# A change to a kernel

A Trainium2 kernel in Tile for eight cores. Each change is traced through the code before it is run; then its result is given, and at the end why.

## The reference

~~~python
import jax, jax.numpy as jnp
from jax import lax
import numpy as np
D_MODEL = 1024
BATCH = 1
SEQ = 2048
DEPTH = 1
HEAD_DIM = 64
N_Q_HEADS = 8
N_KV_HEADS = 2
GROUP = N_Q_HEADS // N_KV_HEADS
ATTN_WIDTH = N_Q_HEADS * HEAD_DIM
KV_WIDTH = N_KV_HEADS * HEAD_DIM
WINDOW = 128
BLOCK = 128
ROT_DIM = HEAD_DIM // 4
ROPE_THETA = 500000.0
CONV_WIDTH = D_MODEL - ATTN_WIDTH
CONV_K = 3
MIX_WIDTH = ATTN_WIDTH + CONV_WIDTH
IN_SPLITS = [ATTN_WIDTH, KV_WIDTH, KV_WIDTH, ATTN_WIDTH,
             CONV_WIDTH, CONV_WIDTH, CONV_WIDTH, CONV_WIDTH]
IN_WIDTH = sum(IN_SPLITS)
EPS = 1e-5
kernel_name = "hybrid_swa_sink_shortconv_block"
def rms_norm(x, g):
    xf = x.astype(jnp.float32)
    y = xf * lax.rsqrt(jnp.mean(xf * xf, axis=-1, keepdims=True) + EPS)
    return (y * g.astype(jnp.float32)).astype(x.dtype)
def partial_rope(t, pos):
    half = ROT_DIM // 2
    inv_freq = ROPE_THETA ** (-jnp.arange(0, ROT_DIM, 2, dtype=jnp.float32) / ROT_DIM)
    ang = pos.astype(jnp.float32)[:, None] * inv_freq[None, :]
    cos = jnp.cos(ang)[None, :, None, :]
    sin = jnp.sin(ang)[None, :, None, :]
    rot = t[..., :ROT_DIM].astype(jnp.float32)
    x1, x2 = rot[..., :half], rot[..., half:]
    r = jnp.concatenate([x1 * cos - x2 * sin, x2 * cos + x1 * sin], axis=-1)
    return jnp.concatenate([r.astype(t.dtype), t[..., ROT_DIM:]], axis=-1)
def sliding_window_sink_attention(q, k, v, sinks):
    B, S, _, D = q.shape
    nb = S // BLOCK
    qb = q.reshape(B, nb, BLOCK, N_KV_HEADS, GROUP, D)
    kb = k.reshape(B, nb, BLOCK, N_KV_HEADS, D)
    vb = v.reshape(B, nb, BLOCK, N_KV_HEADS, D)
    pad = ((0, 0), (1, 0), (0, 0), (0, 0), (0, 0))
    kk = jnp.concatenate([jnp.pad(kb, pad)[:, :-1], kb], axis=2)
    vv = jnp.concatenate([jnp.pad(vb, pad)[:, :-1], vb], axis=2)
    scale = 1.0 / np.sqrt(D)
    s = jnp.einsum('bnqkgd,bnskd->bnkgqs', qb, kk,
                   preferred_element_type=jnp.float32) * scale
    qi = jnp.arange(BLOCK)[:, None]
    kj = jnp.arange(2 * BLOCK)[None, :]
    delta = qi + BLOCK - kj
    band = (delta >= 0) & (delta < WINDOW)
    valid = (jnp.arange(nb)[:, None] * BLOCK + kj - BLOCK) >= 0
    mask = (band[None] & valid[:, None, :])[None, :, None, None]
    s = jnp.where(mask, s, -jnp.inf)
    sink = sinks.astype(jnp.float32).reshape(N_KV_HEADS, GROUP)[None, None, :, :, None, None]
    m = jnp.maximum(jnp.max(s, axis=-1, keepdims=True), sink)
    p = jnp.exp(s - m)
    denom = jnp.sum(p, axis=-1, keepdims=True) + jnp.exp(sink - m)
    prob = (p / denom).astype(v.dtype)
    o = jnp.einsum('bnkgqs,bnskd->bnqkgd', prob, vv,
                   preferred_element_type=jnp.float32)
    return o.reshape(B, S, N_Q_HEADS * D).astype(q.dtype)
def causal_short_conv(u, w):
    S = u.shape[1]
    up = jnp.pad(u, ((0, 0), (CONV_K - 1, 0), (0, 0)))
    y = w[0] * up[:, 0:S]
    for j in range(1, CONV_K):
        y = y + w[j] * up[:, j:j + S]
    return y
def setup_float32(seed: int = 0) -> dict:
    key = jax.random.key(0)
    ks = jax.random.split(key, 8)
    f32 = jnp.float32
    x = jax.random.normal(ks[0], (BATCH, SEQ, D_MODEL), f32)
    norm_g = 1.0 + 0.02 * jax.random.normal(ks[1], (D_MODEL,), f32)
    w_in = jax.random.normal(ks[2], (D_MODEL, IN_WIDTH), f32) * D_MODEL ** -0.5
    sinks = 0.5 * jax.random.normal(ks[3], (N_Q_HEADS,), f32)
    conv_w = jax.random.normal(ks[4], (CONV_K, CONV_WIDTH), f32) * CONV_K ** -0.5
    w_out = jax.random.normal(ks[5], (MIX_WIDTH, D_MODEL), f32) * MIX_WIDTH ** -0.5
    final_g = 1.0 + 0.02 * jax.random.normal(ks[6], (D_MODEL,), f32)
    return {"x": x, "norm_g": norm_g, "w_in": w_in, "sinks": sinks,
            "conv_w": conv_w, "w_out": w_out, "final_g": final_g}
def reference_float32(x, norm_g, w_in, sinks, conv_w, w_out, final_g):
    B, S, _ = x.shape
    pos = jnp.arange(S, dtype=jnp.int32)
    h = x
    for _ in range(DEPTH):
        xn = rms_norm(h, norm_g)
        proj = jnp.einsum('bsd,de->bse', xn, w_in)
        offs = list(np.cumsum(IN_SPLITS)[:-1])
        q, k, v, g_attn, b_gate, c_gate, h_in, g_conv = jnp.split(proj, offs, axis=-1)
        q = partial_rope(q.reshape(B, S, N_Q_HEADS, HEAD_DIM), pos)
        k = partial_rope(k.reshape(B, S, N_KV_HEADS, HEAD_DIM), pos)
        v = v.reshape(B, S, N_KV_HEADS, HEAD_DIM)
        attn = sliding_window_sink_attention(q, k, v, sinks)
        y_attn = attn * jax.nn.silu(g_attn)
        y_conv = b_gate * causal_short_conv(c_gate * h_in, conv_w)
        y_conv = y_conv * jax.nn.silu(g_conv)
        mix = jnp.concatenate([y_attn, y_conv], axis=-1)
        h = h + jnp.einsum('bse,ed->bsd', mix, w_out)
    return rms_norm(h, final_g)
_drawn_inputs = setup_float32
def setup_float32(seed=0):
    import zlib
    import numpy as np
    out = dict(_drawn_inputs(seed))
    spreads = {}
    factors = {'norm_g': 3.397, 'sinks': 64.0, 'final_g': 7.503}
    for name, (base, spread) in spreads.items():
        noise = np.random.default_rng([zlib.crc32(name.encode()), seed]).standard_normal(out[name].shape)
        drawn = base * np.exp(spread * noise) if base else spread * noise
        out[name] = __import__('jax').numpy.asarray(drawn.astype(out[name].dtype))
    for name, factor in factors.items():
        out[name] = (out[name] * factor).astype(out[name].dtype)
    return out
def setup_inputs():
    return {k: jnp.asarray(v).astype(jnp.bfloat16) for k, v in setup_float32(0).items()}
def reference(**inputs):
    out = reference_float32(**{k: v.astype(jnp.float32) for k, v in inputs.items()})
    return jax.tree.map(lambda v: v.astype(jnp.bfloat16), out)
~~~

## The kernel

This version passes the check below.

~~~python
import numpy as np
import ml_dtypes
from contextlib import ExitStack
from concourse import bass, mybir
from concourse.libnrt import PhysicalAddress, logical_to_physical_core_id
from concourse.replica_groups import get_dma_mask_from_physical
BF = mybir.dt.bfloat16
F32 = mybir.dt.float32
ALU = mybir.AluOpType
ACT = mybir.ActivationFunctionType
ET = mybir.EngineType
SEQ, D, NCORE = 2048, 1024, 8
TOK = SEQ // NCORE
KC = D // 128
QC, KCOL, VC, GA, BG, CG, HI, GC = 0, 512, 640, 768, 1280, 1792, 2304, 2816
EPS = 1e-5
NEG = -1e30
def input_shard_spec():
    return {"x": (None, ("core_a", "core_b", "hbm"), None)}
def _tables():
    freq = 500000.0 ** (-np.arange(0, 16, 2, dtype=np.float32) / 16.0)
    rope = np.zeros((NCORE, 128, 2, TOK), np.float32)
    mask = np.zeros((NCORE, 128, 2, 256), np.float32)
    flag = np.ones((NCORE, 128, 1), np.float32)
    flag[0] = 0.0
    qi = np.arange(128)[:, None]
    kj = np.arange(256)[None, :]
    band = (kj > qi) & (kj <= qi + 128)
    for c in range(NCORE):
        pos = (c * TOK + np.arange(TOK)).astype(np.float32)
        ang = pos[None, :] * freq[:, None].astype(np.float32)
        rope[c, :, 0, :] = 1.0
        for h in range(2):
            rope[c, h * 64 : h * 64 + 8, 0] = np.cos(ang)
            rope[c, h * 64 + 8 : h * 64 + 16, 0] = np.cos(ang)
            rope[c, h * 64 : h * 64 + 8, 1] = -np.sin(ang)
            rope[c, h * 64 + 8 : h * 64 + 16, 1] = np.sin(ang)
        for t in range(2):
            ok = band & ((kj >= 128) if (c == 0 and t == 0) else True)
            mask[c, :, t, :] = np.where(ok, 0.0, NEG)
    pairs = np.zeros((128, 2, 128), np.float32)
    for i, n in enumerate((64, 32)):
        pairs[:, i, :] = np.arange(128)[:, None] % n == np.arange(128)[None, :] % n
    sel = np.zeros((16, 4, 128), np.float32)
    for j in range(4):
        for p in range(128):
            h = 2 * j + p // 64
            sel[h, j, p] = sel[8 + h, j, p] = 0.5
    return rope, mask, flag, pairs, sel
def _phys(rank_base, rank):
    return logical_to_physical_core_id(rank_base + rank)
def _route(arm, dst_rank, engines=16):
    base = arm.logical - arm.logical % 8
    dst = _phys(base, dst_rank)
    mask = get_dma_mask_from_physical(int(arm) % 128, dst)
    bits = [b for b in range(16) if mask >> b & 1][:engines]
    pa = PhysicalAddress.from_phys(dst, node_id=arm.node_id_4)
    return dict(pid=pa.pnc, routing_id=pa.rid, dma_engine_mask=sum(1 << b for b in bits))
def _sent_by(arm, src_rank):
    base = arm.logical - arm.logical % 8
    full = bin(get_dma_mask_from_physical(_phys(base, src_rank), int(arm) % 128)).count("1")
    return min(full, 8) if src_rank in FAR else full
NEAR, FAR = (0, 1, 2, 3), (4, 5, 6, 7)
def kernel(tc, ins, outs):
    nc = tc.nc
    x, w_in, w_out = ins["x"], ins["w_in"], ins["w_out"]
    norm_g, sinks, conv_w, final_g = ins["norm_g"], ins["sinks"], ins["conv_w"], ins["final_g"]
    xr = x.rearrange("o s d -> (o s) d")
    outr = outs[0].rearrange("o s d -> (o s) d")
    bf = ml_dtypes.bfloat16
    rope_np, mask_np, flag_np, pair_np, sel_np = _tables()
    rope_d = nc.inline_tensor(rope_np.astype(bf), name="ropetab")
    mask_d = nc.inline_tensor(mask_np.astype(bf), name="masktab")
    flag_d = nc.inline_tensor(flag_np, name="flagtab")
    pair_d = nc.inline_tensor(pair_np, name="pairtab")
    sel_d = nc.inline_tensor(sel_np.astype(bf), name="seltab")
    with ExitStack() as st:
        cst = st.enter_context(tc.tile_pool(name="cst", bufs=1))
        wk = st.enter_context(tc.tile_pool(name="wk", bufs=2))
        ps = st.enter_context(tc.tile_pool(name="ps", bufs=8, space=bass.MemoryType.PSUM))
        def bank(dt=F32):
            return ps.tile([128, 512 if dt == F32 else 1024], dt, name="bank", tag="bank")
        recv = [cst.tile([128, NCORE, D], BF, name=f"recv{t}") for t in range(2)]
        HB = cst.tile([128, 3, 128], BF, name="HB")
        UH = cst.tile([128, 4, 2], BF, name="UH")
        cc = st.enter_context(
            tc.collective(
                replica_groups=[list(range(8))],
                shared_outs=[recv[1][:], recv[0][:], HB[:], UH[:]],
                sems=14,
            )
        )
        S_KV, S_U = cc.sems[0], cc.sems[1]
        S_NEAR, S_FAR = cc.sems[2:8], cc.sems[8:14]
        ident = cst.tile([128, 128], BF, name="ident")
        nc.gpsimd.memset(ident[:], 1.0)
        nc.gpsimd.affine_select(
            out=ident[:], in_=ident[:], compare_op=ALU.is_equal, fill=0.0, base=0, pattern=[[-1, 128]],
            channel_multiplier=1,
        )
        pid = nc.gpsimd.partition_id()
        xs = [cst.tile([128, D], BF, name=f"x{t}") for t in range(2)]
        small = cst.tile([8, 128], BF, name="small")
        smallw = cst.tile([12, 128], BF, name="smallw")
        nc.scalar.dma_start(out=small[:], in_=norm_g.rearrange("(k p) -> k p", p=128))
        nc.sync.dma_start(out=xs[1][:], in_=xr[128:256, :])
        nc.sync.dma_start(out=xs[0][:], in_=xr[0:128, :])
        win = cst.tile([128, KC, 3328], BF, name="win")
        wv = w_in.rearrange("(k p) c -> p k c", p=128)
        flight = []
        def paced(i, depth):
            if len(flight) >= depth:
                tc.add_manual_dep(
                    i.ins, flight[-depth].ins.name,
                    mybir.DependencyInfo(mybir.DependencyClass.Sync, mybir.DependencyReason.DATA),
                    reason="pace",
                )
            flight.append(i)
        def load_w(c0, n, depth=3):
            paced(nc.sync.dma_start(out=win[:, :, c0 : c0 + n], in_=wv[:, :, c0 : c0 + n]), depth)
        load_w(KCOL, 256)
        rope = cst.tile([128, 2, TOK], BF, name="rope")
        nc.gpsimd.dma_start(out=rope[:], in_=rope_d[bass.ds(pid, 1)].rearrange("c p a f -> (c p) a f"))
        mask = cst.tile([128, 2, 256], BF, name="mask")
        nc.gpsimd.dma_start(out=mask[:], in_=mask_d[bass.ds(pid, 1)].rearrange("c p a f -> (c p) a f"))
        flag = cst.tile([128, 1], F32, name="flag")
        nc.gpsimd.dma_start(out=flag[:], in_=flag_d[bass.ds(pid, 1), :, :].rearrange("c p f -> (c p) f"))
        load_w(QC, 256)
        load_w(QC + 256, 256)
        load_w(GA, 256)
        snk = cst.tile([128, 8], BF, name="snk")
        nc.sync.dma_start(out=snk[:], in_=sinks.rearrange("(o h) -> o h", o=1).partition_broadcast(128))
        nc.sync.dma_start(out=smallw[:], in_=conv_w.rearrange("j (t p) -> (j t) p", p=128))
        load_w(GA + 256, 256)
        for half in range(2):
            for base in (CG, HI):
                load_w(base + 256 * half, 256)
        sel = cst.tile([16, 4, 128], BF, name="sel")
        nc.sync.dma_start(out=sel[:], in_=sel_d[:, :, :])
        for half in range(2):
            for base in (GC, BG):
                load_w(base + 256 * half, 256)
        gfin2 = cst.tile([128, 512], BF, name="gfin2")
        gfin4 = cst.tile([128, 256], BF, name="gfin4")
        pairm = cst.tile([128, 2, 128], F32, name="pairm")
        wout = cst.tile([128, KC, D], BF, name="wout")
        for hf in range(4):
            paced(nc.sync.dma_start(
                out=wout[:, 2 * hf : 2 * hf + 2, :],
                in_=w_out[256 * hf : 256 * hf + 256, :].rearrange("(t p) c -> p t c", p=128),
            ), 4)
        gf = final_g.rearrange("(o h) -> o h", o=1)
        for n, g in ((2, gfin2), (4, gfin4)):
            w, p = D // n, 128 // n
            for c in range(n):
                nc.sync.dma_start(out=g[c * p : c * p + p, :], in_=gf[:, c * w : c * w + w].partition_broadcast(p))
        nc.sync.dma_start(out=pairm[:], in_=pair_d[:, :, :])
        xres = [cst.tile([128, 512], BF, name=f"xres{i}") for i in range(2)]
        for i in range(2):
            for c in range(2):
                nc.sync.dma_start(
                    out=xres[i][c * 64 : c * 64 + 64, :],
                    in_=xr[128 + 64 * i : 192 + 64 * i, c * 512 : c * 512 + 512],
                )
        mhalf = cst.tile([128, 1], F32, name="mhalf")
        nc.gpsimd.memset(mhalf[:], -0.5)
        epsc = cst.tile([128, 1], F32, name="epsc")
        nc.gpsimd.memset(epsc[:], EPS)
        warm = cst.tile([128, 512], BF, name="warm")
        nc.vector.memset(warm[:], 0.0)
        ones = cst.tile([128, 128], F32, name="ones")
        nc.vector.memset(ones[:], 1.0)
        tiny = cst.tile([128, 1], F32, name="tiny")
        mixT = cst.tile([128, KC, TOK], BF, name="mixT")
        xgT = cst.tile([128, 2, KC, 128], BF, name="xgT")
        xnT = cst.tile([128, KC, TOK], BF, name="xnT")
        KV = cst.tile([128, 2, 3, 128], BF, name="KV")
        qT = cst.tile([128, 4, TOK], BF, name="qT")
        sg = cst.tile([128, 4, TOK], BF, name="sg")
        U = cst.tile([128, 4, 2 + TOK], BF, name="U")
        Y = cst.tile([128, 4, TOK], BF, name="Y")
        us = cst.tile([128, 4, 2], BF, name="us")
        pcol = cst.tile([128, 8], F32, name="pcol")
        wtap = cst.tile([128, 2, 12], BF, name="wtap")
        nsnk = cst.tile([128, 8], F32, name="nsnk")
        psnk = cst.tile([128, 8], F32, name="psnk")
        msq = cst.tile([128, 2], F32, name="msq")
        rin = cst.tile([128, 2], F32, name="rin")
        nrin = cst.tile([128, 2], F32, name="nrin")
        rb = cst.tile([128, TOK], F32, name="rb")
        st.enter_context(tc.manual_schedule(engines={ET.PE, ET.DVE, ET.Activation}))
        def dummy(n):
            for _ in range(n):
                wb = bank()
                nc.tensor.matmul(wb[:], lhsT=warm[:, 0:128], rhs=warm[:], start=True, stop=True)
        nc.scalar.activation(tiny[:], ones[:, 0:1], ACT.Exp)
        dummy(5)
        tp0 = bank(BF)
        nc.tensor.transpose(tp0[:, 0:8], small[:], ident[0:8, 0:8])
        nc.vector.tensor_copy(pcol[:, 0:8], tp0[:, 0:8])
        SPLIT = {1: 8, 0: 5}
        tps = {}
        for t in (1, 0):
            for a, b in ((0, SPLIT[t]), (SPLIT[t], KC)):
                if a < b:
                    tp = tps[t, a] = bank(BF)
                    for k in range(a, b):
                        nc.tensor.transpose(
                            tp[:, (k - a) * 128 : (k - a + 1) * 128], xs[t][:, k * 128 : (k + 1) * 128], ident[:]
                        )
        dummy(2)
        for t in (1, 0):
            junk = wk.tile([128, D], BF, name="junk", tag="junk", bufs=2)
            nc.scalar.activation(junk[:], xs[t][:], ACT.Square, scale=1.0 / 32, accum_out=msq[:, t : t + 1])
            nc.gpsimd.tensor_tensor(msq[:, t : t + 1], msq[:, t : t + 1], epsc[:], ALU.add)
            nc.gpsimd.tensor_tensor(rin[:, t : t + 1], msq[:, t : t + 1], mhalf[:], ALU.pow)
        for t in (1, 0):
            nd = SPLIT[t]
            nc.vector.tensor_tensor(
                xgT[:, t, 0:nd],
                tps[t, 0][:, 0 : nd * 128].rearrange("p (k c) -> p k c", k=nd),
                pcol[:].unsqueeze(2)[:, 0:nd].to_broadcast([128, nd, 128]),
                ALU.mult,
            )
            for k in range(nd, KC):
                nc.scalar.activation(
                    xgT[:, t, k], tps[t, nd][:, (k - nd) * 128 : (k - nd + 1) * 128], ACT.Copy,
                    scale=pcol[:, k : k + 1],
                )
        def proj(o, c0, t0, t1):
            for k in range(KC):
                nc.tensor.matmul(
                    o, lhsT=win[:, k, c0 : c0 + 128], rhs=xnT[:, k, t0:t1], start=(k == 0), stop=(k == KC - 1)
                )
        def proj_raw(o, c0, t):
            for k in range(KC):
                nc.tensor.matmul(
                    o, lhsT=win[:, k, c0 : c0 + 128], rhs=xgT[:, t, k], start=(k == 0), stop=(k == KC - 1)
                )
        shuf = [(i ^ 8) if i < 16 else i for i in range(32)]
        def rotate(raw, nj, t0, t1):
            n = nj * (t1 - t0)
            sh = wk.tile([128, 512], BF, name="sh", tag="sh", bufs=2)
            nc.vector.stream_shuffle(sh[:, 0:n], raw[:, 0:n], shuf)
            v = lambda a: a[:, 0:n].rearrange("p (j t) -> p j t", j=nj)
            tb = lambda i: rope[:, i : i + 1, t0:t1].to_broadcast([128, nj, t1 - t0])
            nc.vector.tensor_tensor(v(sh), v(sh), tb(1), ALU.mult)
            nc.vector.tensor_tensor(v(raw), v(raw), tb(0), ALU.mult)
            return sh
        def raw_tile():
            return wk.tile([128, 512], BF, name="raw", tag="raw", bufs=2)
        kp, vp, rp = bank(), bank(), bank()
        dgs = {}
        for t in (1, 0):
            dg = wk.tile([128, 128], F32, name="dg")
            nc.scalar.activation(dg[:], ident[:], ACT.Copy, scale=rin[:, t : t + 1])
            dgs[t] = dg
        for t in (1, 0):
            proj_raw(kp[:, t * 128 : (t + 1) * 128], KCOL, t)
            for k in range(KC):
                nc.tensor.matmul(
                    vp[:, t * 128 : (t + 1) * 128],
                    lhsT=xgT[:, t, k],
                    rhs=win[:, k, VC : VC + 128],
                    start=(k == 0),
                    stop=(k == KC - 1),
                )
        for t in (1, 0):
            nc.tensor.matmul(rp[:, t * 128 : (t + 1) * 128], lhsT=ones[:], rhs=dgs[t][:], start=True, stop=True)
        nc.scalar.copy(rb[:], rp[:, 0:TOK])
        for t in (1, 0):
            nc.scalar.activation(
                KV[:, t, 2, :], vp[:, t * 128 : (t + 1) * 128], ACT.Copy, scale=rin[:, t : t + 1]
            )
        def scale_x(eng, a, b):
            eng.tensor_tensor(
                xnT[:, a:b, :].rearrange("p k (t c) -> p k t c", t=2),
                xgT[:, :, a:b].rearrange("p t k c -> p k t c"),
                rb[:].rearrange("p (t c) -> p t c", t=2).unsqueeze(1).to_broadcast([128, b - a, 2, 128]),
                ALU.mult,
            )
        qp = {1: bank(), 0: bank()}
        for j in range(0, 4, 2):
            for t in (1, 0):
                for jj in (j, j + 1):
                    proj_raw(qp[t][:, jj * 128 : (jj + 1) * 128], QC + jj * 128, t)
        qraw = {}
        for t in (1, 0):
            qraw[t] = raw_tile()
            nc.scalar.activation(qraw[t][:], qp[t][:], ACT.Copy, scale=0.125)
        def query_rope(t):
            sh = rotate(qraw[t], 4, t * 128, t * 128 + 128)
            v = lambda a: a[:].rearrange("p (j t) -> p j t", j=4)
            nc.vector.tensor_tensor(qT[:, :, t * 128 : t * 128 + 128], v(qraw[t]), v(sh), ALU.add)
        raw = wk.tile([128, TOK], BF, name="kraw")
        nc.vector.tensor_tensor(raw[:], kp[:, 0:TOK], rb[:], ALU.mult)
        scale_x(nc.gpsimd, 5, 8)
        sh = rotate(raw, 1, 0, TOK)
        for z in range(2):
            p = slice(z * 64, z * 64 + 64)
            nc.vector.tensor_tensor(
                KV[p, :, z, :],
                raw[p, 0:TOK].rearrange("p (t c) -> p t c", t=2),
                sh[p, 0:TOK].rearrange("p (t c) -> p t c", t=2),
                ALU.add,
            )
        scale_x(nc.vector, 0, 3)
        scale_x(nc.vector, 3, 5)
        for z in range(2):
            p, o = slice(z * 64, z * 64 + 64), slice(64 - z * 64, 128 - z * 64)
            nc.vector.tensor_copy(KV[o, :, z, :], KV[p, :, z, :])
        for arm in tc.SwitchCoreId([ET.Pool]):
            cc.remote_dma(HB[:], KV[:, 1], remote_sem=S_KV, **_route(arm, (arm.logical + 1) % 8, 8))
        cc.wait_inc(S_KV, 8, acquire=[HB[:]])
        nc.gpsimd.tensor_scalar(nrin[:], rin[:], -1.0, None, ALU.mult)
        query_rope(1)
        tpw = bank(BF)
        nc.tensor.transpose(tpw[:, 0:12], smallw[:], ident[0:12, 0:12])
        nc.vector.tensor_scalar(wtap[:, 1], tpw[:, 0:12], 0.5, None, ALU.mult)
        nc.vector.tensor_copy(wtap[:, 0], tpw[:, 0:12])
        nc.vector.tensor_scalar(nsnk[:], snk[:], -1.0, None, ALU.mult)
        nc.vector.tensor_copy(psnk[:], snk[:])
        query_rope(0)
        gp = {1: bank(), 0: bank()}
        def gate_mm(j):
            for t in (1, 0):
                for jj in (j, j + 1):
                    proj(gp[t][:, jj * 128 : (jj + 1) * 128], GA + jj * 128, t * 128, t * 128 + 128)
        gth = {}
        def gate_tanh(t):
            gth[t] = wk.tile([128, 512], BF, name="th", tag="th", bufs=2)
            nc.scalar.activation(gth[t][:], gp[t][:], ACT.Tanh, scale=0.5)
        def gate_attn(t):
            v = lambda a: a[:].rearrange("p (j t) -> p j t", j=4)
            nc.vector.scalar_tensor_tensor(
                sg[:, :, t * 128 : t * 128 + 128], v(gth[t]), 1.0, v(gp[t]), ALU.add, ALU.mult
            )
        class Att:
            pass
        att = []
        for t in range(2):
            a = Att()
            a.sb = {}
            a.PT = {}
            a.rmax = cst.tile([128, 8], F32, name=f"rmax{t}")
            a.nm = cst.tile([128, 8], F32, name=f"nm{t}")
            a.es = cst.tile([128, 8], F32, name=f"es{t}")
            a.den = cst.tile([128, 8], F32, name=f"den{t}")
            a.rden = cst.tile([128, 8], F32, name=f"rden{t}")
            a.rr = cst.tile([128, 16], BF, name=f"rr{t}")
            a.rT = cst.tile([16, 128], BF, name=f"rT{t}")
            a.sm = cst.tile([128, 8, 256], F32, name=f"sm{t}")
            a.P = cst.tile([128, 8, 256], BF, name=f"P{t}")
            a.PT = cst.tile([128, 2, 2, 4, 128], BF, name=f"PT{t}")
            a.sgb = cst.tile([128, 4, 128], BF, name=f"sgb{t}")
            att.append(a)
        def scores_mm(t, g):
            sb = att[t].sb[g] = [bank() for z in range(2)]
            for i in range(2):
                for z in range(2):
                    p = slice(z * 64, z * 64 + 64)
                    q = qT[p, 2 * g + i, t * 128 : (t + 1) * 128]
                    o = sb[z][:, i * 256 : i * 256 + 256]
                    if t == 1:
                        nc.tensor.matmul(
                            o.rearrange("p (b s) -> p b s", b=2), lhsT=q, rhs=KV[p, :, g, :], start=True, stop=True
                        )
                    else:
                        nc.tensor.matmul(o[:, 0:128], lhsT=q, rhs=HB[p, g, :], start=True, stop=True)
                        nc.tensor.matmul(o[:, 128:256], lhsT=q, rhs=KV[p, 0, g, :], start=True, stop=True)
        def scores_max(t, g):
            a = att[t]
            for z in range(2):
                for i in range(2):
                    h = 4 * g + 2 * i + z
                    nc.vector.tensor_tensor_reduce(
                        out=a.sm[:, h, :],
                        in0=a.sb[g][z][:, i * 256 : i * 256 + 256],
                        in1=mask[:, t, :],
                        scale=1.0,
                        scalar=NEG,
                        op0=ALU.add,
                        op1=ALU.max,
                        accum_out=a.rmax[:, h : h + 1],
                    )
            hs = slice(4 * g, 4 * g + 4)
            nc.vector.scalar_tensor_tensor(
                a.nm[:, hs], a.rmax[:, hs], nrin[:, t : t + 1], nsnk[:, hs], ALU.mult, ALU.min
            )
            nc.vector.tensor_tensor(a.es[:, hs], a.nm[:, hs], psnk[:, hs], ALU.add)
        def scores_exp(t, g, js=range(4)):
            a = att[t]
            for j in js:
                h = 4 * g + j
                nc.scalar.activation(
                    a.P[:, h, :], a.sm[:, h, :], ACT.Exp, bias=a.nm[:, h : h + 1], scale=rin[:, t : t + 1],
                    accum_out=a.den[:, h : h + 1],
                )
            if g == 1 and js[-1] == 3:
                nc.scalar.activation(a.es[:], a.es[:], ACT.Exp)
        def denom(t):
            a = att[t]
            nc.vector.tensor_tensor(a.den[:], a.den[:], a.es[:], ALU.add)
            nc.vector.reciprocal(a.rden[:], a.den[:])
            nc.vector.tensor_copy(a.rr[:, 0:8], a.rden[:])
            nc.vector.tensor_tensor(a.rr[:, 8:16], a.rden[:], a.rr[:, 0:8], ALU.subtract)
        def denom_T(t):
            a = att[t]
            tp = bank()
            nc.tensor.matmul(tp[0:16, 0:128], lhsT=a.rr[:], rhs=ident[:], start=True, stop=True)
            nc.scalar.copy(a.rT[:], tp[0:16, 0:128])
        def denom_gate(t):
            a = att[t]
            bc = bank()
            for j in range(4):
                nc.tensor.matmul(
                    bc[:, j * 128 : (j + 1) * 128], lhsT=sel[:, j, :], rhs=a.rT[:], start=True, stop=True
                )
            nc.vector.tensor_tensor(
                a.sgb[:], sg[:, :, t * 128 : (t + 1) * 128], bc[:].rearrange("p (j q) -> p j q", j=4), ALU.mult
            )
        def probs_T(t, g):
            a = att[t]
            tp = bank(BF)
            for b in range(2):
                for j in range(4):
                    o = (b * 4 + j) * 128
                    nc.tensor.transpose(tp[:, o : o + 128], a.P[:, g * 4 + j, b * 128 : (b + 1) * 128], ident[:])
            nc.scalar.copy(a.PT[:, g], tp[:].rearrange("p (b j q) -> p b j q", b=2, j=4))
        def attend(t):
            a = att[t]
            op = bank()
            for g in range(2):
                for b in range(2):
                    for z in range(2):
                        v = HB[:, 2, g * 64 : g * 64 + 64] if t + b == 0 else KV[:, t + b - 1, 2, g * 64 : g * 64 + 64]
                        nc.tensor.matmul(
                            op[z * 64 : z * 64 + 64, g * 256 : g * 256 + 256],
                            lhsT=v,
                            rhs=a.PT[:, g, b].rearrange("p (i z) q -> p z i q", z=2)[:, z],
                            start=(b == 0),
                            stop=(b == 1),
                        )
            nc.vector.tensor_tensor(
                mixT[:, 0:4, t * 128 : (t + 1) * 128], op[:].rearrange("p (j q) -> p j q", j=4), a.sgb[:], ALU.mult
            )
        SPAN = [(0, 126), (126, 256)]
        def conv_in(e, t, n=1):
            t0, t1 = SPAN[t]
            w = t1 - t0
            cp = bank()
            for a, base in ((0, CG), (1, HI)):
                for i in range(n):
                    o = (a * n + i) * w
                    proj(cp[:, o : o + w], base + (e + i) * 128, t0, t1)
            v = cp[:, 0 : 2 * n * w].rearrange("p (a i c) -> p a i c", a=2, i=n)
            cs = wk.tile([128, n, w], BF, name="cs", tag=f"cs{t}", bufs=4 // n)
            nc.scalar.copy(cs[:], v[:, 0])
            def mul():
                nc.vector.tensor_tensor(U[:, e : e + n, 2 + t0 : 2 + t1], v[:, 1], cs[:], ALU.mult)
            return mul
        Y1 = cst.tile([128, 4, 128], BF, name="Y1")
        Y2 = cst.tile([128, 4, 128], BF, name="Y2")
        def tap(t, j, n):
            return wtap[:, t, 4 * j : 4 * j + 4].unsqueeze(2).to_broadcast([128, 4, n])
        def conv_taps01(t):
            a, b = (128, 256) if t else (2, 128)
            nc.gpsimd.tensor_tensor(Y[:, :, a:b], U[:, :, a:b], tap(t, 0, b - a), ALU.mult)
            nc.gpsimd.tensor_tensor(Y1[:, :, 0 : b - a], U[:, :, a + 1 : b + 1], tap(t, 1, b - a), ALU.mult)
        def conv_tap2(t):
            a, b = (128, 256) if t else (2, 128)
            nc.vector.tensor_tensor(Y2[:, :, 0 : b - a], U[:, :, a + 2 : b + 2], tap(t, 2, b - a), ALU.mult)
            nc.vector.tensor_tensor(Y[:, :, a:b], Y[:, :, a:b], Y1[:, :, 0 : b - a], ALU.add)
            nc.vector.tensor_tensor(Y[:, :, a:b], Y[:, :, a:b], Y2[:, :, 0 : b - a], ALU.add)
        def conv_edge():
            nc.gpsimd.tensor_scalar(U[:, :, 0:2], UH[:], flag[:], None, ALU.mult)
            acc = wk.tile([128, 4, 2], F32, name="acc")
            tmp = wk.tile([128, 4, 2], F32, name="tmp")
            w = lambda j: tap(0, j, 2)
            nc.gpsimd.tensor_tensor(acc[:], U[:, :, 0:2], w(0), ALU.mult)
            nc.gpsimd.tensor_tensor(tmp[:], U[:, :, 1:3], w(1), ALU.mult)
            nc.gpsimd.tensor_tensor(acc[:], acc[:], tmp[:], ALU.add)
            nc.gpsimd.tensor_tensor(tmp[:], U[:, :, 2:4], w(2), ALU.mult)
            nc.gpsimd.tensor_tensor(Y[:, :, 0:2], acc[:], tmp[:], ALU.add)
        def conv_gate(es, t0, t1, mid=None):
            n, m = t1 - t0, len(es)
            gc, gb = bank(), bank()
            view = lambda a: a[:, 0 : m * n].rearrange("p (i c) -> p i c", i=m)
            r = None
            for i, e in enumerate(es):
                proj(gc[:, i * n : i * n + n], GC + e * 128, t0, t1)
                if mid and i == max(m - 2, 0):
                    r = mid()
            sc = wk.tile([128, m, n], BF, name="sc", tag="sc", bufs=2)
            if t0 < 128:
                nc.scalar.activation(sc[:], view(gc), ACT.Silu)
                silu = None
            else:
                th = wk.tile([128, m, n], BF, name="thc", tag="thc", bufs=2)
                nc.scalar.activation(th[:], view(gc), ACT.Tanh, scale=0.5)
                def silu():
                    nc.vector.scalar_tensor_tensor(sc[:], th[:], 1.0, view(gc), ALU.add, ALU.mult)
            def taps():
                nc.vector.tensor_tensor(sc[:], sc[:], Y[:, es[0] : es[-1] + 1, t0:t1], ALU.mult)
            def last(mid=None):
                r = None
                for i, e in enumerate(es):
                    proj(gb[:, i * n : i * n + n], BG + e * 128, t0, t1)
                    if mid and i == 0:
                        r = mid()
                for a, b in ((0, n),) if t0 != 64 else ((0, n // 2), (n // 2, n)):
                    nc.vector.tensor_tensor(
                        mixT[:, 4 + es[0] : 5 + es[-1], t0 + a : t0 + b], view(gb)[:, :, a:b], sc[:, :, a:b], ALU.mult
                    )
                return r
            return silu, taps, last, r
        PIECES = [(128, 64, 2), (192, 64, 2), (0, 64, 2), (64, 32, 4), (96, 32, 4)]
        PARTS = [(0, 0, 64), (1, 0, 64), (2, 0, 32), (2, 32, 32), (3, 0, 32), (4, 0, 32)]
        def landing(i, ranks):
            p, a, m = PARTS[i]
            t0 = PIECES[p][0] + a
            return recv[t0 // 128][t0 % 128 : t0 % 128 + m, ranks, :]
        def rows(i):
            p, a, m = PARTS[i]
            t0 = PIECES[p][0] + a
            return outr.rearrange("(r p) d -> p r d", p=TOK)[t0 : t0 + m]
        def exchange(*sends):
            for arm in tc.SwitchCoreId([ET.Pool]):
                rank = arm.logical % 8
                for i, y in sends if rank else ():
                    p, a, m = PARTS[i]
                    n, w = PIECES[p][1:]
                    sem = S_NEAR[i] if rank in NEAR else S_FAR[i]
                    r = _route(arm, 0, 16 if rank in NEAR else 8)
                    pieces = []
                    for c in range(w):
                        cols = slice(c * D // w, (c + 1) * D // w)
                        dst = bass.Dst(
                            landing(i, rank)[:, cols], rid=r["routing_id"], pnc=r["pid"], write_sem=sem.sem
                        )
                        pieces.append(([y[c * n + a : c * n + a + m, :]], [dst]))
                    cc.remote_dma_fused(
                        [bass.RemoteDMATransfer(dma_engine_mask=r["dma_engine_mask"], pieces=pieces)]
                    )
        def store(i):
            for arm in tc.SwitchCoreId([ET.Pool, ET.SP]):
                if arm.logical % 8 == 0:
                    for ranks, sem in ((NEAR, S_NEAR[i]), (FAR, S_FAR[i])):
                        sl = slice(ranks[0], ranks[-1] + 1)
                        cc.wait_entry_barrier(synchronizes=[])
                        cc.wait_inc(sem, sum(_sent_by(arm, r) for r in ranks if r), acquire=[landing(i, sl)])
                        nc.sync.dma_start(out=rows(i)[:, sl, :], in_=landing(i, sl))
        def output_mm(i, ob, k0, k1):
            t0, n, w = PIECES[i]
            f = D // w
            for k in range(k0, k1):
                for c in range(w):
                    cols = slice(c * f, c * f + f)
                    if k < 0:
                        l, rh = ident[:, t0 % 128 : t0 % 128 + n], xs[t0 // 128][:, cols]
                    else:
                        l, rh = mixT[:, k, t0 : t0 + n], wout[:, k, cols]
                    nc.tensor.matmul(
                        ob[c * n : c * n + n, 0:f], lhsT=l, rhs=rh, start=(k == (0 if i < 2 else -1)), stop=(k == KC - 1)
                    )
        def output_sq(i, ob):
            f = D // PIECES[i][2]
            if i < 2:
                h = wk.tile([128, 512], F32, name="h", tag="h", bufs=2)
                nc.vector.tensor_tensor(h[:], ob[:], xres[i][:], ALU.add)
                ob = h
            jk = wk.tile([128, 512], BF, name="junk3", tag="junk", bufs=2)
            s = wk.tile([128, 1], F32, name="s")
            nc.scalar.activation(jk[:, 0:f], ob[:, 0:f], ACT.Square, scale=1.0 / 32, accum_out=s[:])
            return ob, s
        def output(i):
            ob = bank()
            output_mm(i, ob, 0 if i < 2 else -1, KC)
            return output_sq(i, ob)
        def output_rms(i, ob, s):
            pb = bank()
            nc.tensor.matmul(pb[:, 0:1], lhsT=pairm[:, PIECES[i][2] // 4, :], rhs=s[:], start=True, stop=True)
            ms = wk.tile([128, 1], F32, name="ms")
            nc.vector.tensor_scalar(ms[:], pb[:, 0:1], EPS, None, ALU.add)
            r = wk.tile([128, 1], F32, name="rout")
            nc.gpsimd.tensor_tensor(r[:], ms[:], mhalf[:], ALU.pow)
            return r
        def output_std(i, ob, s):
            pb = bank()
            nc.tensor.matmul(pb[:, 0:1], lhsT=pairm[:, PIECES[i][2] // 4, :], rhs=s[:], start=True, stop=True)
            r = wk.tile([128, 1], F32, name="std")
            nc.scalar.activation(r[:], pb[:, 0:1], ACT.Sqrt, bias=epsc[:])
            nc.vector.reciprocal(r[:], r[:])
            return r
        def output_y(i, ob, r):
            w = PIECES[i][2]
            y = cst.tile([128, D // w], BF, name=f"y{i}")
            nc.vector.scalar_tensor_tensor(
                y[:], ob[:, 0 : D // w], r[:], (gfin2 if w == 2 else gfin4)[:], ALU.mult, ALU.mult
            )
            return y
        def own_rows(i, y, copy, groups=None):
            p, a, m = PARTS[i]
            n, w = PIECES[p][1:]
            f = D // w
            for c in groups or range(w):
                copy(landing(i, 0)[:, c * f : c * f + f], y[c * n + a : c * n + a + m, :])
        gate_mm(0)
        scores_mm(1, 0)
        scores_mm(1, 1)
        gate_mm(2)
        scores_max(1, 0)
        gate_tanh(1)
        scores_exp(1, 0)
        gate_tanh(0)
        u0, u1 = conv_in(0, 1), conv_in(1, 1)
        gate_attn(1)
        scores_max(1, 1)
        gate_attn(0)
        scores_exp(1, 1)
        u0()
        u1()
        v01 = conv_in(0, 0, 2)
        scores_mm(0, 0)
        scores_mm(0, 1)
        scores_max(0, 0)
        v01()
        u2, u3 = conv_in(2, 1), conv_in(3, 1)
        u2()
        u3()
        nc.vector.tensor_copy(us[:], U[:, :, TOK : TOK + 2])
        conv_taps01(1)
        probs_T(1, 0)
        probs_T(1, 1)
        for arm in tc.SwitchCoreId([ET.Pool]):
            cc.remote_dma(UH[:], us[:], remote_sem=S_U, **_route(arm, (arm.logical + 1) % 8, 8))
        cc.wait_inc(S_U, 8, acquire=[UH[:]])
        denom(1)
        scores_max(0, 1)
        g01 = conv_gate((0, 1), 128, 256, lambda: (denom_T(1), scores_exp(0, 0, (0, 1))))
        scores_exp(0, 0, (2, 3))
        conv_tap2(1)
        g01[0]()
        g01[1]()
        g01[2]()
        scores_exp(0, 1, (0, 1))
        denom_gate(1)
        g23 = conv_gate((2, 3), 128, 256)
        scores_exp(0, 1, (2, 3))
        attend(1)
        g23[0]()
        g23[1]()
        g23[2]()
        v23 = conv_in(2, 0, 2)
        denom(0)
        v23()
        conv_taps01(0)
        conv_edge()
        probs_T(0, 0)
        probs_T(0, 1)
        denom_T(0)
        conv_tap2(0)
        o0 = output(0)
        nc.scalar.activation(tiny[:], ones[:, 0:1], ACT.Silu)
        denom_gate(0)
        attend(0)
        b1 = bank()
        output_mm(1, b1, 0, 4)
        r0 = output_rms(0, *o0)
        y0 = output_y(0, o0[0], r0)
        exchange((0, y0))
        output_mm(1, b1, 4, KC)
        o1 = output_sq(1, b1)
        own_rows(0, y0, nc.vector.tensor_copy)
        store(0)
        ga = conv_gate((0, 1, 2, 3), 0, 64)
        ga[1]()
        r1 = ga[2](lambda: output_rms(1, *o1))
        y1 = output_y(1, o1[0], r1)
        exchange((1, y1))
        own_rows(1, y1, nc.vector.tensor_copy)
        store(1)
        o2 = output(2)
        gb = conv_gate((0, 1, 2, 3), 64, 128, lambda: output_rms(2, *o2))
        y2 = output_y(2, o2[0], gb[3])
        exchange((2, y2), (3, y2))
        gb[1]()
        gb[2]()
        for i in (2, 3):
            own_rows(i, y2, nc.vector.tensor_copy)
            store(i)
        nc.scalar.activation(tiny[:], ones[:, 0:1], ACT.Sqrt)
        b3, b4 = bank(), bank()
        output_mm(3, b3, -1, 4)
        output_mm(4, b4, -1, 1)
        output_mm(3, b3, 4, KC)
        o3 = output_sq(3, b3)
        output_mm(4, b4, 1, 6)
        r3 = output_std(3, *o3)
        output_mm(4, b4, 6, KC)
        o4 = output_sq(4, b4)
        y3 = output_y(3, o3[0], r3)
        own_rows(4, y3, nc.vector.tensor_copy, (1, 2))
        own_rows(4, y3, nc.scalar.copy, (0,))
        r4 = output_std(4, *o4)
        y4 = output_y(4, o4[0], r4)
        exchange((4, y3), (5, y4))
        own_rows(4, y3, nc.gpsimd.tensor_copy, (3,))
        store(4)
        own_rows(5, y4, nc.scalar.copy, (0,))
        own_rows(5, y4, nc.vector.tensor_copy, (1, 2))
        own_rows(5, y4, nc.gpsimd.tensor_copy, (3,))
        store(5)
~~~

## The check

Each version is built for the chip and then run in the instruction-level simulator with its race detector on. The run must end, and the outputs must be finite and agree with the reference within bounds. A version can fail by a data race, a semaphore race, a deadlock, NaN or inf, wrong values, a read of memory that it has not written, or a refusal by the build. The simulator fills memory that was never written with NaN and refuses most reads of bytes that still belong to an earlier tile. Tile gives a tile its slot at its first write; tiles of one tag take their slots in the order in which the code first writes them, while other ready work may be reordered; a deadlock over slots is found when the kernel is built.

## Change 1, to the kernel above

~~~diff
--- before.py
+++ after.py
@@ -99,9 +99,12 @@
             channel_multiplier=1,
         )
         pid = nc.gpsimd.partition_id()
+        sel = cst.tile([128, 4, 128], BF, name="sel")
+        rrs = cst.tile([128, 2, 128], BF, name="rrs")
         xs = [cst.tile([128, D], BF, name=f"x{t}") for t in range(2)]
         small = cst.tile([8, 128], BF, name="small")
-        smallw = cst.tile([12, 128], BF, name="smallw")
+        smallw = cst.tile([128, 128], BF, name="smallw")
+        nc.gpsimd.memset(smallw[:], 0.0)
         nc.scalar.dma_start(out=small[:], in_=norm_g.rearrange("(k p) -> k p", p=128))
         nc.sync.dma_start(out=xs[1][:], in_=xr[128:256, :])
         nc.sync.dma_start(out=xs[0][:], in_=xr[0:128, :])
@@ -130,13 +133,12 @@
         load_w(GA, 256)
         snk = cst.tile([128, 8], BF, name="snk")
         nc.sync.dma_start(out=snk[:], in_=sinks.rearrange("(o h) -> o h", o=1).partition_broadcast(128))
-        nc.sync.dma_start(out=smallw[:], in_=conv_w.rearrange("j (t p) -> (j t) p", p=128))
+        nc.sync.dma_start(out=smallw[0:12, :], in_=conv_w.rearrange("j (t p) -> (j t) p", p=128))
         load_w(GA + 256, 256)
         for half in range(2):
             for base in (CG, HI):
                 load_w(base + 256 * half, 256)
-        sel = cst.tile([16, 4, 128], BF, name="sel")
-        nc.sync.dma_start(out=sel[:], in_=sel_d[:, :, :])
+        nc.sync.dma_start(out=sel[0:16], in_=sel_d[:, :, :])
         for half in range(2):
             for base in (GC, BG):
                 load_w(base + 256 * half, 256)
@@ -162,13 +164,15 @@
                     out=xres[i][c * 64 : c * 64 + 64, :],
                     in_=xr[128 + 64 * i : 192 + 64 * i, c * 512 : c * 512 + 512],
                 )
+        warm = cst.tile([128, 512], BF, name="warm")
+        nc.vector.memset(warm[:], 0.0)
         mhalf = cst.tile([128, 1], F32, name="mhalf")
         nc.gpsimd.memset(mhalf[:], -0.5)
+        nc.gpsimd.memset(sel[:], 0.0)
+        nc.gpsimd.memset(rrs[:], 0.0)
         epsc = cst.tile([128, 1], F32, name="epsc")
         nc.gpsimd.memset(epsc[:], EPS)
-        warm = cst.tile([128, 512], BF, name="warm")
-        nc.vector.memset(warm[:], 0.0)
-        ones = cst.tile([128, 128], F32, name="ones")
+        ones = cst.tile([128, 128], BF, name="ones")
         nc.vector.memset(ones[:], 1.0)
         tiny = cst.tile([128, 1], F32, name="tiny")
         mixT = cst.tile([128, KC, TOK], BF, name="mixT")
@@ -250,11 +254,12 @@
         def raw_tile():
             return wk.tile([128, 512], BF, name="raw", tag="raw", bufs=2)
         kp, vp, rp = bank(), bank(), bank()
-        dgs = {}
+        dg = cst.tile([128, 2, 2, 128], BF, name="dg")
         for t in (1, 0):
-            dg = wk.tile([128, 128], F32, name="dg")
-            nc.scalar.activation(dg[:], ident[:], ACT.Copy, scale=rin[:, t : t + 1])
-            dgs[t] = dg
+            nc.vector.tensor_scalar(dg[:, 0, t], ident[:], rin[:, t : t + 1], None, ALU.mult)
+            nc.vector.scalar_tensor_tensor(
+                dg[:, 1, t], ident[:], rin[:, t : t + 1], dg[:, 0, t], ALU.mult, ALU.subtract
+            )
         for t in (1, 0):
             proj_raw(kp[:, t * 128 : (t + 1) * 128], KCOL, t)
             for k in range(KC):
@@ -265,8 +270,8 @@
                     start=(k == 0),
                     stop=(k == KC - 1),
                 )
-        for t in (1, 0):
-            nc.tensor.matmul(rp[:, t * 128 : (t + 1) * 128], lhsT=ones[:], rhs=dgs[t][:], start=True, stop=True)
+        for i in range(2):
+            nc.tensor.matmul(rp[:, 0:TOK], lhsT=ones[:], rhs=dg[:, i], start=(i == 0), stop=(i == 1))
         nc.scalar.copy(rb[:], rp[:, 0:TOK])
         for t in (1, 0):
             nc.scalar.activation(
@@ -315,7 +320,7 @@
         nc.gpsimd.tensor_scalar(nrin[:], rin[:], -1.0, None, ALU.mult)
         query_rope(1)
         tpw = bank(BF)
-        nc.tensor.transpose(tpw[:, 0:12], smallw[:], ident[0:12, 0:12])
+        nc.tensor.transpose(tpw[:, 0:128], smallw[:], ident[:])
         nc.vector.tensor_scalar(wtap[:, 1], tpw[:, 0:12], 0.5, None, ALU.mult)
         nc.vector.tensor_copy(wtap[:, 0], tpw[:, 0:12])
         nc.vector.tensor_scalar(nsnk[:], snk[:], -1.0, None, ALU.mult)
@@ -347,8 +352,8 @@
             a.es = cst.tile([128, 8], F32, name=f"es{t}")
             a.den = cst.tile([128, 8], F32, name=f"den{t}")
             a.rden = cst.tile([128, 8], F32, name=f"rden{t}")
-            a.rr = cst.tile([128, 16], BF, name=f"rr{t}")
-            a.rT = cst.tile([16, 128], BF, name=f"rT{t}")
+            a.rr = rrs[:, t]
+            a.rT = cst.tile([128, 128], BF, name=f"rT{t}")
             a.sm = cst.tile([128, 8, 256], F32, name=f"sm{t}")
             a.P = cst.tile([128, 8, 256], BF, name=f"P{t}")
             a.PT = cst.tile([128, 2, 2, 4, 128], BF, name=f"PT{t}")
@@ -407,8 +412,8 @@
         def denom_T(t):
             a = att[t]
             tp = bank()
-            nc.tensor.matmul(tp[0:16, 0:128], lhsT=a.rr[:], rhs=ident[:], start=True, stop=True)
-            nc.scalar.copy(a.rT[:], tp[0:16, 0:128])
+            nc.tensor.matmul(tp[:, 0:128], lhsT=a.rr, rhs=ident[:], start=True, stop=True)
+            nc.scalar.copy(a.rT[:], tp[:, 0:128])
         def denom_gate(t):
             a = att[t]
             bc = bank()
@@ -426,7 +431,7 @@
                 for j in range(4):
                     o = (b * 4 + j) * 128
                     nc.tensor.transpose(tp[:, o : o + 128], a.P[:, g * 4 + j, b * 128 : (b + 1) * 128], ident[:])
-            nc.scalar.copy(a.PT[:, g], tp[:].rearrange("p (b j q) -> p b j q", b=2, j=4))
+            return lambda: nc.scalar.copy(a.PT[:, g], tp[:].rearrange("p (b j q) -> p b j q", b=2, j=4))
         def attend(t):
             a = att[t]
             op = bank()
@@ -506,7 +511,7 @@
                 r = None
                 for i, e in enumerate(es):
                     proj(gb[:, i * n : i * n + n], BG + e * 128, t0, t1)
-                    if mid and i == 0:
+                    if mid and i == 2:
                         r = mid()
                 for a, b in ((0, n),) if t0 != 64 else ((0, n // 2), (n // 2, n)):
                     nc.vector.tensor_tensor(
@@ -630,8 +635,8 @@
         u3()
         nc.vector.tensor_copy(us[:], U[:, :, TOK : TOK + 2])
         conv_taps01(1)
-        probs_T(1, 0)
-        probs_T(1, 1)
+        probs_T(1, 0)()
+        probs_T(1, 1)()
         for arm in tc.SwitchCoreId([ET.Pool]):
             cc.remote_dma(UH[:], us[:], remote_sem=S_U, **_route(arm, (arm.logical + 1) % 8, 8))
         cc.wait_inc(S_U, 8, acquire=[UH[:]])
@@ -656,13 +661,14 @@
         v23()
         conv_taps01(0)
         conv_edge()
-        probs_T(0, 0)
-        probs_T(0, 1)
+        tp = probs_T(0, 0)
         denom_T(0)
+        tp()
+        probs_T(0, 1)()
+        denom_gate(0)
         conv_tap2(0)
         o0 = output(0)
         nc.scalar.activation(tiny[:], ones[:, 0:1], ACT.Silu)
-        denom_gate(0)
         attend(0)
         b1 = bank()
         output_mm(1, b1, 0, 4)
~~~

### Trace

**Step 1. The hunks in order.**
- a) `sel` becomes `[128, 4, 128]` and is declared early. `rrs [128, 2, 128]` is new. `smallw` grows to 128 partitions and gets a Pool memset before its load.
- b) The conv_w load now targets `smallw[0:12, :]`, and the table load now targets `sel[0:16]`.
- c) `warm` moves up. Pool memsets of `sel[:]` and `rrs[:]` are added after `mhalf`. `ones` becomes bf16.
- d) `dg` becomes one bf16 tile `[128, 2, 2, 128]`, written by two vector ops per t.
- e) The `rp` matmuls become a two-term accumulation over 256 columns.
- f) The transpose of `smallw` is now full 128x128.
- g) `a.rr` is a slice of `rrs`, and `a.rT` has 128 partitions.
- h) `denom_T` writes and copies 128 rows.
- i) `probs_T` returns its copy as a lambda. All calls are changed.
- j) `mid` in `last` fires at i == 2.
- k) Near the end, `denom_T(0)` moves before the copy of `probs_T(0, 0)`, and `denom_gate(0)` moves before `conv_tap2(0)`.

**Step 2. smallw: who writes rows 12..127?**
`nc.gpsimd.memset(smallw[:], 0.0)` stands before `nc.sync.dma_start(out=smallw[0:12, :], ...)` in the code. The DMA overlaps the memset on rows 0..11, so the write-after-write edge puts the DMA second. Rows 0..11 end with conv_w and rows 12..127 with zero. The transpose `tpw[:, 0:128]` then yields the 12 taps in columns 0..11, and the readers use `tpw[:, 0:12]`. This is sound. Output and input are both bf16, in a bf16 bank of 1024 columns.

**Step 3. sel: in which order are its writes traced?**
Writer one is `nc.sync.dma_start(out=sel[0:16], in_=sel_d[:, :, :])`, between the CG/HI loads and the GC/BG loads. Writer two is `nc.gpsimd.memset(sel[:], 0.0)`, after the `xres` loads and after `nc.gpsimd.memset(mhalf[:], -0.5)`.

In code order the DMA comes first and the memset second, which is the reverse of smallw. Does the memset spare rows 0..15? Its operand is `sel[:]`, all 128 partitions and all 512 elements. Could the scheduler run it before the DMA? Both write rows 0..15 of one tile, so the tracked write-after-write dependency follows program order, and the memset waits for the DMA's completion. Reordering is only open to work without such an edge. So the memset lands last.

Is `sel` loaded again later? Its only other mention is the read `lhsT=sel[:, j, :]` in `denom_gate`. Hence `sel` is zero throughout when it is read, on any schedule.

**Step 4. What follows from sel = 0.**
In `denom_gate(t)`, four matmuls write `bc[:, j * 128 : (j + 1) * 128]` from `lhsT=sel[:, j, :]` and `rhs=a.rT[:]`. For j = 0, each output is a sum over 128 rows of 0 times rT, which is 0 as long as rT is finite. j = 1, j = 2 and j = 3 give the same.

Is rT finite? Its rows come from `a.rr`. Columns 0..15 are `rden` and its bf16 remainder, and columns 16..127 are the zeros of the `rrs` memset. `a.nm` is the minimum of the negated scaled maximum and the negated sink, so exponents are at most about 0 and the larger of the two terms is about 1. So den is about 1 or more, and rden is finite. No NaN arises.

Then `a.sgb` = `sg` * 0 = 0, and `mixT[:, 0:4, ...]` = op * sgb = 0 for t = 1 and t = 0. The whole attention half of the mix vanishes on all eight cores.

**Step 5. Is that loss visible?**
In the reference, `y_attn = attn * silu(g_attn)` feeds half of the 1024 rows of `w_out`. The sinks are scaled by 64, to a spread near 32, so heads with a large positive sink contribute almost nothing. With norm_g near 3.4, q and k entries have spread near 3.4 and scores spread near 11, so the row maximum over 128 keys is near 30. Eight sinks drawn around zero leave several heads with negative or moderate sinks, whose probabilities sum to about one. Their outputs are of the order of v (about 3.4) times silu of gates of the same size. A zero there shifts h by several units before the final norm, whose gain is about 7.5. The difference is far above bf16 rounding.

**Step 6. rrs.**
The memset of `rrs[:]` stands before any `denom` call, and `denom(1)` and `denom(0)` write columns 0..15 of their own t afterwards. `a.rr = rrs[:, t]` is an access pattern of shape [128, 128], which `a.rr[:, 0:8]` slices further. This one is in the right order.

**Step 7. dg and rp.**
`dg[:, 0, t]` takes the rounded diagonal and `dg[:, 1, t]` the remainder, both on the vector engine with a [128, 1] fp32 scalar. All operands are in SBUF, starting at partition 0. `rp[:, 0:TOK]` is 256 fp32 columns, 1024 bytes, within one 2 KiB bank. start at i = 0 and stop at i = 1 make one group. rhs `dg[:, i]` is [128, 2, 128] against a 256-column output, the same kind of shape pair that `attend` uses. `ones` in bf16 holds 1 exactly. `ones[:, 0:1]` as the input of the tiny activations is legal in bf16, since ScalarE takes either dtype. Values come out right to about 16 bits.

**Step 8. PSUM banks and order at the tail.**
The PE order is now: transposes of (0, 0), denom matmul, transposes of (0, 1), four bc matmuls. The ScalarE order is: rT copy, PT copy of g = 0, PT copy of g = 1. The bc matmuls wait for rT, which comes first on ScalarE. The vector engine reads bc before `conv_tap2(0)`, and none of its earlier work waits on anything later. Three or four banks are held at once out of 8, each freed by a reader that stands in the code before the next long-held bank. No cycle appears. `denom(0)` precedes `denom_T(0)`.

**Step 9. mid at i == 2.**
The only `last` call with `mid` is `ga[2]`, whose es has four entries, so i reaches 2 and `r1` is set. The other calls pass no mid.

**Step 10. Does the late Pool memset block anything?**
It waits for the `sel` DMA on the SP queue. That queue's loads are paced only against other loads, and the `sel` load needs nothing from Pool. This may cost time, but it does not deadlock. The orders between DMA, memset and PE reads are tracked, so no race arises either.

**Step 11. Weighing.**
One fault stands: the memset of `sel` follows the load of its table and erases it on every schedule. Build, slots and races show nothing ahead of it, and values stay finite. The forecast is that the run ends with finite outputs that lack the attention part and differ from the reference.

Verdict before the run: it gives wrong values (chance of passing: 3 in 100).

### Result

The version gave wrong values.

~~~text
AssertionError: relative error 7.226920e-02 > 2e-2
assert 0.07226920157179768 < 0.02
~~~

## Trying a fix

Step 3 found this fault: `nc.gpsimd.memset(sel[:], 0.0)` follows the load into `sel[0:16]`. The relative error 7.226920e-02, over the bound 2e-2, fits a lost attention half beside a larger convolution half. The memset has to precede the load, so that only rows 16..127 stay zero.

~~~diff
--- before.py
+++ after.py
@@ -139,4 +139,5 @@
             for base in (CG, HI):
                 load_w(base + 256 * half, 256)
+        nc.gpsimd.memset(sel[:], 0.0)
         nc.sync.dma_start(out=sel[0:16], in_=sel_d[:, :, :])
         for half in range(2):
@@ -169,5 +170,4 @@
         mhalf = cst.tile([128, 1], F32, name="mhalf")
         nc.gpsimd.memset(mhalf[:], -0.5)
-        nc.gpsimd.memset(sel[:], 0.0)
         nc.gpsimd.memset(rrs[:], 0.0)
         epsc = cst.tile([128, 1], F32, name="epsc")
~~~

The write-after-write edge now makes the load of `sel[0:16]` wait for the memset, so rows 0..15 hold the table and rows 16..127 hold zero when `denom_gate` reads them. No space or bank count changes. The SP load waits on a Pool memset that itself waits for no load, so no cycle forms. The main risk is a smaller error in `dg` or `rrs` that the lost attention hid; Steps 6 and 7 hold against it. Chance of passing: 93 in 100.

The patched version passed the check.

The run confirms that with the memset ahead of the load `denom_gate` reads the table. No smaller error in `dg` or `rrs` exceeds the bounds; this does not prove any other hunk alone, and the patched version was not run on a chip. The patch cures the fault and keeps the whole change. The `sel` load now waits for a Pool memset. The same memset could also stand beside the declaration of `sel`.

## Why change 1 failed

The rule that decides the case is that two writes of the same bytes of one tile keep their program order; it comes from the language's dependency tracking. Before the change `sel` had 16 partitions and the load as its only writer, so no order could lose the table. A chip would be harmed as well: the generated semaphores enforce the same order, so it would compute the same zeros (not run).

The trace in hindsight. The forecast was right. Step 3 decided it: the reversed order of load and memset, against the correct order for `smallw` in step 2. Step 4 carried the zero into `mixT` correctly.

Step 10 goes too far in "paced only against other loads": the `smallw` load on the same queue also waits for the Pool memset of `smallw`, as step 2 itself says. That memset is the first write of `smallw` and waits for no load, so the conclusion of step 10, no deadlock, holds.

Step 5 rests on estimates of spread rather than on printed values. The result settles its doubt: the loss is visible. That the patched version passes settles for the simulator the doubts of steps 6 to 9 on `rrs`, `dg`, the banks and `mid`.

To carry over. When a tile is enlarged and zero-filled around a partial load, check that a fill which also covers the loaded rows stands before the load in the code: tracked write order protects whichever write comes last, even when that is the wrong one.
